# A change to a kernel

A Trainium2 kernel in Tile for eight cores. Each change is traced through the code before it is run; then its result is given, and at the end why.

## The inputs

From the reference program:

~~~python
D_MODEL = 2048
BATCH = 1
SEQ = 256
DEPTH = 1
CHUNK = 64
D_BRANCH = D_MODEL // 2
HEAD_DIM = 64
RWKV_HEADS = D_BRANCH // HEAD_DIM
ATTN_HEADS = D_BRANCH // HEAD_DIM
LORA_DECAY = 64
LORA_ICLR = 64
DECAY_SCALE = 0.606531
PAST_CHUNKS = 8
PAST = PAST_CHUNKS * CHUNK
BAND = (PAST_CHUNKS + 1) * CHUNK
REL_CLIP = 256
N_BRANCH = 2
NORM_EPS = 1e-6
GN_EPS = 64e-5
IN_SIZES = (D_BRANCH,) * 8 + (D_MODEL,) * 2
D_IN = sum(IN_SIZES)
kernel_name = "hybrid_rwkv7_chunkattn_gated_block"
_first_inputs = setup_float32
_narrow_inputs = setup_float32
~~~

The reference program's inputs, by name, type and shape, before any split over the cores:

~~~text
x: bfloat16 [1, 256, 2048]
pre_norm_g: bfloat16 [1, 2048]
post_norm_g: bfloat16 [1, 2048]
w_in: bfloat16 [1, 2048, 12288]
mu_rkv: bfloat16 [1, 3, 1024]
mu_wa: bfloat16 [1, 2, 2048]
w0: bfloat16 [1, 1024]
w1: bfloat16 [1, 2048, 64]
w2: bfloat16 [1, 64, 1024]
a0: bfloat16 [1, 1024]
a1: bfloat16 [1, 2048, 64]
a2: bfloat16 [1, 64, 1024]
k_k: bfloat16 [1, 1024]
k_a: bfloat16 [1, 1024]
r_k: bfloat16 [1, 16, 64]
ln_x_g: bfloat16 [1, 1024]
ln_x_b: bfloat16 [1, 1024]
rel_bias: bfloat16 [1, 16, 513]
w_branch_rwkv: bfloat16 [1, 1024, 2048]
w_branch_attn: bfloat16 [1, 1024, 2048]
b_merge: bfloat16 [1, 2, 2048]
w_out: bfloat16 [1, 2048, 2048]
~~~

## The kernel

This version passes the check below.

~~~python
from concourse import mybir
import concourse.bass as bass
BF = mybir.dt.bfloat16
F = mybir.dt.float32
A = mybir.AluOpType
AF = mybir.ActivationFunctionType
X = mybir.AxisListType.X
GROUPS = [list(range(8))]
DECAY = 0.606531
def input_shard_spec():
    a = ("core_a", "core_b", "hbm")
    return {
        "mu_rkv": (None, None, a),
        "w0": (None, a), "a0": (None, a), "k_k": (None, a), "k_a": (None, a),
        "ln_x_g": (None, a), "ln_x_b": (None, a),
        "w2": (None, None, a), "a2": (None, None, a),
        "r_k": (None, a, None), "rel_bias": (None, a, None),
        "w_branch_rwkv": (None, None, a), "w_branch_attn": (None, None, a),
        "b_merge": (None, None, a), "w_out": (None, None, a),
        "post_norm_g": (None, a),
    }
def kernel(tc, ins, outs):
    with tc.sbuf_pool(name="sb", bufs=1) as sb, tc.psum_pool(name="ps", bufs=1) as pp:
        with tc.manual_schedule(engines={mybir.EngineType.PE}):
            _body(tc, ins, outs, sb, pp)
def _body(tc, ins, outs, sb, pp):
    nc = tc.nc
    V, S, P, PE = nc.vector, nc.scalar, nc.gpsimd, nc.tensor
    out = outs[0]
    TAGS = {"w_r": "wr", "evr": "wr", "w_k": "wk", "eva": "wk",
            "w_qa": "wqa", "evo0": "wqa", "w_ka": "wka", "evo1": "wka"}
    def T(shape, dt, name):
        return sb.tile(shape, dt, name=name, tag=TAGS.get(name, name))
    BUFS = {"c": 2, "pj": 2, "at": 2, "inv": 2}
    def PS(tag, dt=F):
        return pp.tile([128, 512 if dt == F else 1024], dt, name=tag, tag=tag, bufs=BUFS[tag])
    def mm(o, l, r, start=True, stop=True, **k):
        PE.matmul(o, l, r, start=start, stop=stop, **k)
    gm = T([12, 512], BF, "gm")
    nc.scalar.dma_start(out=gm[0:4, :], in_=ins["pre_norm_g"][0].rearrange("(q c) -> q c", q=4))
    nc.scalar.dma_start(out=gm[4:12, :], in_=ins["mu_wa"][0].rearrange("b (q c) -> (b q) c", q=4))
    xv = ins["x"][0].rearrange("(t p) d -> p t d", p=128)
    xq = [T([128, 2, 512], BF, f"x{q}") for q in range(4)]
    w1a1 = T([128, 2, 16, 64], BF, "w1a1")
    def load_x(q):
        nc.sync.dma_start(out=xq[q][:], in_=xv[:, :, 512 * q:512 * q + 512])
    load_x(0)
    for b, n in enumerate(("w1", "a1")):
        nc.sync.dma_start(out=w1a1[:, b].rearrange("p (q i) c -> p q i c", q=4),
                          in_=ins[n][0].rearrange("(q p i) c -> p q i c", q=4, p=128))
    for q in (1, 2, 3):
        load_x(q)
    pid = nc.sync.partition_id()
    rows = T([32, 128], BF, "rows")
    w2a2 = T([128, 128], BF, "w2a2")
    tiny = [(w2a2[0:64, :], ins["w2"][0]), (w2a2[64:128, :], ins["a2"][0]), (rows[0:3, :], ins["mu_rkv"][0])]
    late = []
    for i, n in enumerate(["w0", "a0", "k_k", "k_a", "ln_x_g", "ln_x_b"]):
        (tiny if i < 2 else late).append((rows[3 + i:4 + i, :], ins[n][:, :]))
    late.append((rows[9:10, :], ins["r_k"].rearrange("o h n -> o (h n)")))
    late.append((rows[10:14, :], ins["b_merge"][0].rearrange("b (t p) -> (b t) p", p=128)))
    def load_tiny(n):
        for _ in range(n):
            o, i = tiny.pop(0)
            nc.sync.dma_start(out=o, in_=i)
    wv = ins["w_in"][0].rearrange("(q p i) c -> p q i c", q=4, p=128)
    wg = {}
    def load_w(name, j):
        wg[name] = T([128, 16, 128], BF, "w_" + name)
        for q in range(4):
            nc.sync.dma_start(out=wg[name][:, 4 * q:4 * q + 4], in_=wv[:, q, :, bass.ds(pid * 128 + j * 1024, 128)])
            if tiny:
                load_tiny(1)
    load_w("k", 1)
    load_w("v", 2)
    load_w("r", 0)
    load_w("qa", 4)
    load_w("ka", 5)
    load_w("zr", 3)
    wb = {}
    def load_m(n, j):
        wg[n] = T([128, 16, 256], BF, "w_" + n)
        for q in range(4):
            nc.sync.dma_start(out=wg[n][:, 4 * q:4 * q + 4], in_=wv[:, q, :, bass.ds(pid * 256 + 8192 + j * 2048, 256)])
    def load_b(n, key):
        wb[n] = T([128, 8, 256], BF, "wb_" + n)
        nc.sync.dma_start(out=wb[n][:], in_=ins[key][0].rearrange("(r p) c -> p r c", p=128))
    load_m("ma", 1)
    bw = T([128, 2, 384], BF, "bw")
    rb = ins["rel_bias"]
    for h in range(2):
        rbv = rb[0, h:h + 1, 1:2]
        nc.sync.dma_start(out=bw[:, h, :], in_=bass.AP(rbv.tensor, rbv.offset, [[1, 128], [1, 384]]))
    load_w("va", 6)
    load_w("za", 7)
    load_b("a", "w_branch_attn")
    load_m("mr", 0)
    load_b("r", "w_branch_rwkv")
    wo = T([128, 16, 256], BF, "wo")
    nc.sync.dma_start(out=wo[:], in_=ins["w_out"][0].rearrange("(k p) c -> p k c", p=128))
    gpb = T([128, 256], BF, "gpb")
    gpv = ins["post_norm_g"]
    nc.sync.dma_start(out=gpb[:], in_=gpv[0:1, :].to_broadcast([128, 256]))
    ones = T([128, 128], BF, "ones")
    ident = T([128, 128], BF, "ident")
    V.memset(ones[:], 1.0)
    P.affine_select(ident[:], ones[:], [[-1, 128]], A.is_equal, 0.0, base=0, channel_multiplier=1)
    I32 = mybir.dt.int32
    ti, si, xi = (T([128, 64], I32, n) for n in ("ti", "si", "xi"))
    P.iota(ti[:], [[1, 64]], base=0, channel_multiplier=0)
    P.iota(si[:], [[0, 64]], base=0, channel_multiplier=1)
    V.tensor_scalar(si[:], si[:], 63, None, A.bitwise_and)
    V.tensor_tensor(xi[:], ti[:], si[:], A.bitwise_xor)
    tf, sf, xf = (T([128, 64], F, n) for n in ("tf", "sf", "xf"))
    for o_, i_ in ((tf, ti), (sf, si), (xf, xi)):
        V.tensor_copy(o_[:], i_[:])
    mskT = T([128, 2, 64], BF, "mskT")
    V.tensor_tensor(mskT[:, 0, :], tf[:], sf[:], A.is_gt)
    V.tensor_tensor(mskT[:, 1, :], tf[:], sf[:], A.is_ge)
    V.tensor_tensor(xf[:], xf[:], mskT[:, 0, :], A.mult)
    for o, i in late:
        P.dma_start(out=o, in_=i)
    onesb = T([128, 512], BF, "onesb")
    V.memset(onesb[:], 1.0)
    onesf = T([128, 128], F, "onesf")
    V.memset(onesf[:], 1.0)
    identf = T([128, 128], F, "identf")
    V.tensor_copy(identf[:], ident[:])
    neghalf = T([128, 2], F, "neghalf")
    V.memset(neghalf[:], -0.5)
    bones = T([128, 128], BF, "bones")
    V.memset(bones[:], 0.0)
    V.memset(bones[0:64, 0:64], 1.0)
    V.memset(bones[64:128, 64:128], 1.0)
    hsel = T([128, 2], BF, "hsel")
    V.memset(hsel[:], 0.0)
    V.memset(hsel[0:64, 0:1], 1.0)
    V.memset(hsel[64:128, 1:2], 1.0)
    zeros = T([128, 128], BF, "zeros")
    V.memset(zeros[:], 0.0)
    cmat = T([128, 128], BF, "cmat")
    V.scalar_tensor_tensor(cmat[:], bones[:], -1.0 / 64, ident[:], A.mult, A.add)
    identc2 = T([128, 2, 64], BF, "identc2")
    for i in range(2):
        V.tensor_tensor(identc2[:, i], ident[:, 0:64], ident[:, 64:128], A.add)
    lev = [1, 2, 4, 8, 16, 32]
    lm = {}
    rst = T([128, 4, 65], F, "rst")
    V.memset(rst[:], 1.0)
    V.memset(rst[:, :, 0:1], 0.0)
    hT = T([128, 16, 256], BF, "hT")
    g32 = T([128, 4, 4], F, "g32")
    muwa = T([128, 2, 4, 4], BF, "muwa")
    ssq = T([128, 2, 4], F, "ssq")
    junk = T([128, 512], BF, "junk")
    junka = T([128, 512], BF, "junka")
    wd = T([128, 2, 16, 64], BF, "wd")
    lba = T([128, 257], BF, "lba")
    V.memset(lba[:, 0:1], 0.0)
    E = mybir.EngineType
    warm = T([128, 2], BF, "warm")
    S.activation(warm[:], ones[:, 0:2], AF.Tanh)
    with tc.manual_schedule(engines={E.PE, E.Activation, E.DVE}):
        wps = PS("pj")
        for _ in range(6):
            mm(wps[:, 0:512], ones[:], onesb[:])
        gps = PS("c", BF)
        gpv = gps[:, 0:48].rearrange("p (i n) -> p i n", i=4)
        for i in range(4):
            PE.transpose(gpv[:, i, :], gm[0:12, i::4], ident[0:12, 0:12])
        V.tensor_copy(g32[:], gpv[:, :, 0:4].rearrange("p i q -> p q i"))
        V.tensor_copy(muwa[:], gpv[:, :, 4:12].rearrange("p i (b q) -> p b q i", b=2))
        mu16 = muwa[:].rearrange("p b q i -> p b (q i)")
        def turn(q):
            tp = PS("c" if q % 2 else "at", BF)
            tpv = tp[:].rearrange("p (k t) -> p k t", k=4)
            for i in range(4):
                for j in range(2):
                    PE.transpose(tpv[:, i, 128 * j:128 * j + 128], xq[q][:, j, i::4], ident[:])
            na = 4 if q == 0 else 2
            for i in range(na):
                S.activation(hT[:, 4 * q + i, :], tpv[:, i, :], AF.Copy, scale=g32[:, q, i:i + 1])
            return tpv[:, na:4], na
        def turn_v(q, rest):
            tpv, na = rest
            V.tensor_tensor(hT[:, 4 * q + na:4 * q + 4, :], tpv,
                            g32[:, q, na:4].unsqueeze(2).to_broadcast([128, 4 - na, 256]), A.mult)
        def stat(e, q, j):
            xs_ = xq[q][:, j, :]
            if e is S:
                S.activation(junka[:], xs_, AF.Square, accum_out=ssq[:, j, q:q + 1])
            else:
                V.scalar_tensor_tensor(junk[:], xs_, 1.0, xs_, A.mult, A.mult, accum_out=ssq[:, j, q:q + 1])
        lp1, lp0 = PS("inv"), PS("inv")
        def lora(l, w, q):
            for k in range(4 * q, 4 * q + 4):
                for b in range(2):
                    mm(l[64 * b:64 * b + 64, 0:256], w[:, b, k, :], hT[:, k, :], start=(k == 0), stop=(k == 15))
        def warm_up(n):
            for _ in range(n):
                mm(wps[:, 0:512], ones[:], onesb[:])
        turn(0)
        warm_up(2)
        V.tensor_tensor(wd[:, 0], w1a1[:, 0], mu16[:, 0].unsqueeze(2).to_broadcast([128, 16, 64]), A.mult)
        P.tensor_tensor(wd[:, 1], w1a1[:, 1], mu16[:, 1].unsqueeze(2).to_broadcast([128, 16, 64]), A.mult)
        stat(V, 0, 0)
        turn_v(1, turn(1))
        stat(V, 0, 1)
        stat(V, 1, 0)
        lora(lp0, w1a1, 0)
        turn_v(2, turn(2))
        stat(V, 1, 1)
        stat(S, 2, 1)
        turn_v(3, turn(3))
        stat(V, 2, 0)
        stat(S, 3, 0)
        stat(S, 3, 1)
        lora(lp0, w1a1, 1)
        lora(lp1, wd, 0)
        lora(lp1, wd, 1)
        for q in (2, 3):
            lora(lp0, w1a1, q)
            lora(lp1, wd, q)
        rstd = T([128, 2], F, "rstd")
        V.tensor_reduce(rstd[:], ssq[:], X, A.add)
        V.tensor_scalar(rstd[:], rstd[:], 1.0 / 2048, 1e-6, A.mult, A.add)
        P.tensor_tensor(rstd[:], rstd[:], neghalf[:], A.pow)
        dg = T([128, 2, 128], F, "dg")
        for j in range(2):
            V.tensor_scalar(dg[:, j, :], identf[:], rstd[:, j:j + 1], None, A.mult)
    cb = {}
    for b in lev:
        cb[b] = T([128, 64], BF, f"cb{b}")
        P.tensor_scalar(cb[b][:], xf[:], float(b), None, A.is_ge)
    for b in lev:
        if b == 32:
            lm[b] = cb[b]
        else:
            lm[b] = T([128, 64], BF, f"lm{b}")
            P.tensor_tensor(lm[b][:], cb[b][:], cb[2 * b][:], A.subtract)
    rbc = T([128, 256], F, "rbc")
    def rbc_matmul():
        rps = PS("c")
        mm(rps[:, 0:256], onesf[:], dg[:].rearrange("p a b -> p (a b)"))
        S.activation(rbc[:], rps[:, 0:256], AF.Copy)
    queue = []
    def fill(n):
        while n > 0 and queue:
            try:
                n -= next(queue[0])
            except StopIteration:
                queue.pop(0)
    def drain():
        fill(1 << 20)
    def gproj(w, done, c0=0):
        ps = PS("pj")
        for k_ in range(16):
            mm(ps[:, 0:256], w[:, k_, c0:c0 + 128], hT[:, k_, :], start=(k_ == 0), stop=(k_ == 15))
            if k_ < 15:
                yield 1
        done(ps)
        yield 1
    raws, shf = {}, {}
    for n in "kvr":
        raws[n] = T([128, 257], F, "raw_" + n)
        V.memset(raws[n][:, 0:1], 0.0)
    def shifted(n):
        idx = "rkv".index(n)
        def done(ps):
            raw = raws[n]
            V.tensor_tensor(raw[:, 1:257], ps[:, 0:256], rbc[:], A.mult)
            tmp = T([128, 256], F, "tmp_" + n)
            S.activation(tmp[:], raw[:, 1:257], AF.Copy, scale=vec2[:, idx:idx + 1])
            shf[n] = T([128, 256], BF, "t_" + n)
            V.scalar_tensor_tensor(shf[n][:], raw[:, 0:256], MU(idx), tmp[:], A.mult, A.add)
        return gproj(wg[n], done)
    queue += [shifted("k")]
    fill(15)
    vps = PS("at", BF)
    PE.transpose(vps[:, 0:14], rows[0:14, :], ident[0:14, 0:14])
    vec = T([128, 14], F, "vec")
    V.tensor_copy(vec[:], vps[:, 0:14])
    MU = lambda i: vec[:, i:i + 1]
    KK, KA, LG, LB = vec[:, 5:6], vec[:, 6:7], vec[:, 7:8], vec[:, 8:9]
    vec2 = T([128, 10], F, "vec2")
    V.tensor_scalar(vec2[:, 0:3], vec[:, 0:3], -1.0, 1.0, A.mult, A.add)
    V.tensor_scalar(vec2[:, 3:5], vec[:, 3:5], 0.5, None, A.mult)
    V.tensor_scalar(vec2[:, 5:6], KA, 0.5, None, A.mult)
    V.tensor_scalar(vec2[:, 6:7], KA, -0.5, 1.0, A.mult, A.add)
    bmh = T([128, 4], F, "bmh")
    V.tensor_scalar(bmh[:], vec[:, 10:14], 0.5, None, A.mult)
    rkones = T([128, 128], BF, "rkones")
    V.tensor_scalar(rkones[:], bones[:], vec[:, 9:10], None, A.mult)
    rbc_matmul()
    lt = T([128, 256], BF, "lt")
    V.tensor_tensor(lba[:, 1:257], lp1[:, 0:256], rbc[:], A.mult)
    V.tensor_tensor(lt[:], lp0[:, 0:256], rbc[:], A.mult)
    V.tensor_tensor(lt[:], lt[:], lba[:, 0:256], A.add)
    V.tensor_tensor(lt[:], lt[:], lba[:, 1:257], A.subtract)
    lsb = T([64, 256], BF, "lsb")
    S.activation(lsb[:], lt[0:64, :], AF.Tanh)
    drain()
    k = shf["k"]
    queue += [shifted("v")]
    drain()
    v = shf["v"]
    l2 = PS("c"), PS("c")
    mm(l2[0][:, 0:256], w2a2[0:64, :], lsb[:])
    mm(l2[1][:, 0:256], w2a2[64:128, :], lt[64:128, :])
    tw = T([128, 256], F, "tw")
    ta = T([128, 256], BF, "ta")
    S.activation(tw[:], l2[0][:, 0:256], AF.Tanh, scale=0.5, bias=vec2[:, 3:4])
    S.activation(ta[:], l2[1][:, 0:256], AF.Tanh, scale=0.5, bias=vec2[:, 4:5])
    sq = T([128, 256], BF, "sq")
    S.activation(sq[:], k[:], AF.Square, scale=KK)
    kkr, kf, k2, bb = (T([128, 256], BF, n) for n in ("kkr", "kf", "k2", "bb"))
    V.tensor_scalar(kkr[:], k[:], KK, None, A.mult)
    queue += [shifted("r")]
    fill(8)
    sps = PS("at")
    for j in range(2):
        mm(sps[:, 2 * j:2 * j + 2], sq[:, 128 * j:128 * j + 128], hsel[:])
    nn = T([128, 4], F, "nn")
    V.tensor_scalar(nn[:], sps[:, 0:4], 1e-24, -2.0, A.max, A.mult)
    V.reciprocal(nn[:], nn[:])
    lw = T([128, 4, 65], F, "lw")
    V.memset(lw[:, :, 0:1], 0.0)
    V.tensor_scalar(lw[:, :, 1:65], tw[:].rearrange("p (c t) -> p c t", t=64), -DECAY / 2, -DECAY / 2, A.mult, A.add)
    L5 = T([128, 4, 65], F, "L5")
    fl = lambda t: t.rearrange("p c t -> p (c t)")
    V.tensor_tensor_scan(fl(L5[:]), fl(rst[:]), fl(lw[:]), 0.0, A.mult, A.add)
    c4 = lambda t: t.rearrange("p (c t) -> p c t", t=64)
    eP, eI, eV = (T([128, 256], BF, n) for n in ("eP", "eI", "eV"))
    PC = T([128, 4], F, "PC")
    S.activation(c4(eI[:]), L5[:, :, 1:65], AF.Exp, scale=-1.0)
    S.activation(c4(eV[:]), L5[:, :, 0:64], AF.Exp)
    V.tensor_scalar(kf[:], ta[:], vec2[:, 5:6], vec2[:, 6:7], A.mult, A.add)
    V.scalar_tensor_tensor(bb[:], ta[:], 1.0, kkr[:], A.add, A.mult)
    AR = T([128, 2, 256], BF, "AR")
    bt, kt, be, ke, rk = (T([128, 256], BF, n) for n in ("bt", "kt", "be", "ke", "rk"))
    V.tensor_tensor(bt[:], bb[:], eI[:], A.mult)
    V.tensor_tensor(AR[:, 0, :], kkr[:], eV[:], A.mult)
    qT, kT = T([128, 256], BF, "qT"), T([128, 256], BF, "kT")
    va = T([128, 2, 128], BF, "va")
    def done_q(ps):
        V.scalar_tensor_tensor(qT[:], ps[:, 0:256], 0.125, rbc[:], A.mult, A.mult)
    def done_k(ps):
        V.tensor_tensor(kT[:], ps[:, 0:256], rbc[:], A.mult)
    def gva():
        for j in range(2):
            ps = PS("pj")
            for kb in range(16):
                mm(ps[:, 0:128], hT[:, kb, 128 * j:128 * j + 128], wg["va"][:, kb, :], start=(kb == 0), stop=(kb == 15))
                if kb < 15:
                    yield 0.5
            S.activation(va[:, j, :], ps[:, 0:128], AF.Copy, scale=rstd[:, j:j + 1])
            yield 0.5
    sil = {}
    def gsilu(n):
        def done(ps):
            zs = T([128, 256], F, "zs_" + n)
            V.tensor_tensor(zs[:], ps[:, 0:256], rbc[:], A.mult)
            th = T([128, 256], F, "th_" + n)
            S.activation(th[:], zs[:], AF.Tanh, scale=0.5)
            sil[n] = T([128, 256], F, "sl_" + n)
            V.scalar_tensor_tensor(sil[n][:], th[:], 1.0, zs[:], A.add, A.mult)
        return gproj(wg[n], done)
    tg = {n: T([128, 2, 256], F, "tg" + n) for n in ("ma", "mr")}
    hg = T([128, 2, 256], F, "hg")
    def ggate(n, j):
        bi, js = (0 if n == "mr" else 1), slice(128 * j, 128 * j + 128)
        ps = PS("pj")
        pv = ps[:, 0:256].rearrange("p (c t) -> p c t", c=2)
        for ct in range(2):
            for k_ in range(16):
                mm(pv[:, ct, :], wg[n][:, k_, 128 * ct:128 * ct + 128], hT[:, k_, js], start=(k_ == 0), stop=(k_ == 15))
                if (ct, k_) != (1, 15):
                    yield 0.5
        g = T([128, 2, 128], F, f"g{n}{j}")
        V.tensor_tensor(g[:], pv, rbc[:, js].unsqueeze(1).to_broadcast([128, 2, 128]), A.mult)
        for ct in range(2):
            S.activation(tg[n][:, ct, js], g[:, ct], AF.Tanh, scale=0.5, bias=bmh[:, 2 * bi + ct:2 * bi + ct + 1])
        if n == "mr":
            V.tensor_scalar(hg[:, :, js], tg[n][:, :, js], 0.5, 0.5, A.mult, A.add)
        yield 0.5
    queue += [gproj(wg["qa"], done_q), gproj(wg["ka"], done_k), gsilu("zr"), ggate("ma", 0), ggate("ma", 1), gva(), gsilu("za"),
              ggate("mr", 0)]
    HF = [slice(0, 64), slice(64, 128)]
    def prod(l, i, tag="c"):
        pvs = []
        for h in range(2):
            ps = PS(tag)
            pv = ps[:, 0:128].rearrange("p (j t) -> p j t", j=2)
            for j in range(2):
                for f in range(2):
                    cs = slice(128 * j + 64 * f, 128 * j + 64 * f + 64)
                    mm(pv[HF[f], j, :], l[HF[h], cs], AR[HF[h], i, cs])
            pvs.append(pv)
        return pvs
    def evac(j, o, i):
        if j:
            S.activation(o, i, AF.Copy)
        else:
            V.tensor_copy(o, i)
    while "r" not in shf:
        fill(1)
    r = shf["r"]
    wps = PS("pj")
    def keep_warm(n):
        for _ in range(n):
            mm(wps[:, 0:256], ones[:], onesb[:, 0:256])
    keep_warm(4)
    pvs = prod(bt, 0)
    LabT = T([128, 2, 2, 64], BF, "LabT")
    for j in range(2):
        for h in range(2):
            n1 = nn[:, 2 * j + h:2 * j + h + 1]
            if j:
                S.activation(LabT[:, j, h, :], pvs[h][:, j, :], AF.Copy, scale=n1)
            else:
                V.tensor_scalar(LabT[:, j, h, :], pvs[h][:, j, :], n1, None, A.mult)
    LT = {}
    lab4 = LabT[:].rearrange("p j h t -> p (j h) t")
    TT1 = T([128, 2, 2, 64], BF, "TT1")
    for b in lev:
        LT[b] = T([128, 2, 2, 64], BF, f"LT{b}")
        V.tensor_tensor(LT[b][:].rearrange("p j h t -> p (j h) t"), lab4, lm[b][:].unsqueeze(1).to_broadcast([128, 4, 64]), A.mult)
        if b == 1:
            V.tensor_tensor(TT1[:].rearrange("p j h t -> p j (h t)"), LT[1][:].rearrange("p j h t -> p j (h t)"),
                            identc2[:].rearrange("p h t -> p (h t)").unsqueeze(1).to_broadcast([128, 2, 128]), A.add)
    S.activation(PC[:], L5[:, :, 64], AF.Exp)
    S.activation(c4(eP[:]), L5[:, :, 1:65], AF.Exp)
    V.tensor_tensor(k2[:], k[:], kf[:], A.mult)
    V.tensor_tensor(kt[:], k2[:], eI[:], A.mult)
    V.tensor_tensor(AR[:, 1, :], r[:], eP[:], A.mult)
    pcb = PC[:].unsqueeze(2).to_broadcast([128, 4, 64])
    P.tensor_tensor(c4(be[:]), c4(bt[:]), pcb, A.mult)
    P.tensor_tensor(c4(ke[:]), c4(kt[:]), pcb, A.mult)
    dps = {}
    for c in (1, 2):
        dps[c] = T([128, 128], BF, f"dp{c}")
        P.tensor_scalar(dps[c][:], ident[:], PC[:, c:c + 1], None, A.mult)
    P.tensor_tensor(rk[:], r[:], k2[:], A.mult)
    Wm, Bn, Kn, Vn = {}, {}, {}, {}
    LakT, LrbT, LrkT = (T([128, 2, 2, 64], BF, n) for n in ("LakT", "LrbT", "LrkT"))
    ms = lambda i: mskT[:, i, :].unsqueeze(1).to_broadcast([128, 2, 64])
    def side_lak():
        pvs = prod(kt, 0)
        for h in range(2):
            V.tensor_tensor(LakT[:, :, h, :], pvs[h], ms(0), A.mult)
    def side_nat(j):
        js = slice(128 * j, 128 * j + 128)
        tp = PS("c")
        mm(tp[:, 0:128], v[:, js], cmat[:])
        mm(tp[:, 128:256], AR[:, 0, js], ident[:])
        mm(tp[:, 256:384], ke[:, js], ident[:])
        mm(tp[:, 384:512], be[:, js], ident[:])
        W = T([128, 2, 128], BF, f"W{j}")
        kv = T([128, 2, 128], BF, f"kvn{j}")
        S.activation(kv[:, 1, :], tp[:, 0:128], AF.Copy)
        S.activation(W[:, :, 0:64], tp[:, 128:256].rearrange("p (h d) -> p h d", h=2), AF.Copy)
        V.tensor_copy(kv[:, 0, :], tp[:, 256:384])
        bn = T([128, 2, 64], BF, f"bn{j}")
        for h in range(2):
            V.tensor_scalar(bn[:, h, :], tp[:, 384 + 64 * h:448 + 64 * h], nn[:, 2 * j + h:2 * j + h + 1], None, A.mult)
        Kn[j], Vn[j] = kv[:, 0, :], kv[:, 1, :]
        Bn[j] = bn[:].rearrange("p h d -> p (h d)")
        Wm[j] = W
    def side_lv():
        for j in range(2):
            lv = PS("c")
            for h in range(2):
                for f in range(2):
                    mm(lv[HF[f], 64 * h:64 * h + 64], LakT[HF[f], j, h, :], Vn[j][HF[f], HF[h]])
            evac(j, Wm[j][:, :, 64:128], lv[:, 0:128].rearrange("p (h d) -> p h d", h=2))
    def side_lrb():
        pvs = prod(bt, 1)
        for j in range(2):
            for h in range(2):
                V.scalar_tensor_tensor(LrbT[:, j, h, :], pvs[h][:, j, :], nn[:, 2 * j + h:2 * j + h + 1], mskT[:, 1, :], A.mult, A.mult)
    def side_lrk():
        pvs = prod(kt, 1)
        for h in range(2):
            V.tensor_tensor(LrkT[:, :, h, :], pvs[h], ms(1), A.mult)
    bv = T([128, 256], F, "bv")
    def side_bonus():
        bps = PS("at")
        mm(bps[:, 0:256], rkones[:], rk[:])
        V.tensor_tensor(bv[:], bps[:, 0:256], v[:], A.mult)
    sides = [side_lak, lambda: side_nat(0), lambda: side_nat(1), side_lv, side_lrb, side_lrk, side_bonus]
    def side():
        if sides:
            sides.pop(0)()
    fill(10)
    Tc, TTc = {}, {}
    for j in range(2):
        ps = PS("inv")
        for h in range(2):
            for f in range(2):
                mm(ps[HF[f], 64 * h:64 * h + 64], TT1[HF[f], j, h, :], identc2[HF[f], 0, :])
        t1 = T([128, 2, 64], BF, f"T1_{j}")
        evac(j, t1[:], ps[:, 0:128].rearrange("p (h t) -> p h t", h=2))
        Tc[j], TTc[j] = t1[:], TT1[:, j]
    for b in lev[1:]:
        last = b == lev[-1]
        xs, xp = {}, {}
        for j in range(2):
            xp[j] = PS("inv")
            mm(xp[j][:, 0:128], ident[:], identc2[:].rearrange("p h t -> p (h t)"), stop=False)
        fill(3)
        for j in range(2):
            for h in range(2):
                for f in range(2):
                    mm(xp[j][HF[f], 64 * h:64 * h + 64], LT[b][HF[f], j, h, :], Tc[j][HF[f], h, :], start=False, stop=(h == 1))
            xs[j] = T([128, 2, 64], BF, f"X{b}_{j}")
            evac(j, xs[j][:], xp[j][:, 0:128].rearrange("p (h t) -> p h t", h=2))
        fill(4)
        if b > 2:
            side()
        for j in range(2):
            tps = PS("inv")
            for h in range(2):
                for f in range(2):
                    mm(tps[HF[f], 128 + 64 * h:192 + 64 * h], xs[j][HF[f], h, :], TTc[j][HF[f], h, :])
            if not last:
                for h in range(2):
                    for f in range(2):
                        mm(tps[HF[f], 64 * h:64 * h + 64], TTc[j][HF[f], h, :], xs[j][HF[f], h, :])
            tt = T([128, 2, 2, 64], BF, f"TTn{b}_{j}")
            if last:
                evac(j, tt[:, 1], tps[:, 128:256].rearrange("p (h t) -> p h t", h=2))
            else:
                evac(j, tt[:], tps[:, 0:256].rearrange("p (a h t) -> p a h t", a=2, h=2))
            Tc[j], TTc[j] = tt[:, 0], tt[:, 1]
        fill(2)
        if b > 2:
            side()
    PT = T([128, 2, 2, 256], BF, "PT")
    bias, prb = {}, {}
    for h in range(2):
        for j in range(2):
            n = 128 * (j + 1)
            bt_ = T([128, n], BF, f"bias{h}{j}")
            hi = 255 + 128 * j
            P.tensor_copy(bt_[:], bw[:, h, hi - n + 1:hi + 1][:, ::-1])
            P.memset(bt_[0:64, n - 64:n], -1e30)
            bias[h, j] = bt_
    def score(h, j):
        hs, n = HF[h], 128 * (j + 1)
        sp = PS("at")
        mm(sp[:, 0:n], ident[:], bias[h, j][:], stop=False)
        mm(sp[:, 0:n], qT[hs, 128 * j:128 * j + 128], kT[hs, 0:n], start=False)
        mx = T([128, 1], F, f"mx{h}{j}")
        V.tensor_reduce(mx[:], sp[:, 0:n], X, A.max, negate=True)
        pr = T([128, n], BF, f"pr{h}{j}")
        rsum = T([128, 1], F, f"rsum{h}{j}")
        S.activation(pr[:], sp[:, 0:n], AF.Exp, bias=mx[:], accum_out=rsum[:])
        V.reciprocal(rsum[:], rsum[:])
        pn = T([128, n], BF, f"pn{h}{j}")
        V.tensor_scalar(pn[:], pr[:], rsum[:], None, A.mult)
        prb[h, j] = pn
    def flip(h, j):
        n = 128 * (j + 1)
        tp = PS("inv", BF)
        for kt_ in range(j + 1):
            PE.transpose(tp[:, 128 * kt_:128 * kt_ + 128], prb[h, j][:, 128 * kt_:128 * kt_ + 128], ident[:])
        evac(j, PT[:, h, 0:j + 1, 128 * j:128 * j + 128], tp[:, 0:n].rearrange("p (k q) -> p k q", q=128))
    fill(3)
    G, H, ZT = {}, {}, {}
    flat = lambda t: t.rearrange("p h d -> p (h d)")
    for j in range(2):
        ps = PS("inv")
        for h in range(2):
            for f in range(2):
                mm(ps[HF[f], 128 * h:128 * h + 128], TTc[j][HF[f], h, :], Wm[j][HF[f], h, :])
        gh = T([128, 2, 2, 64], BF, f"GH{j}")
        evac(j, gh[:].rearrange("p a h d -> p h a d"), ps[:, 0:256].rearrange("p (h a d) -> p h a d", h=2, a=2))
        G[j], H[j] = gh[:, 0], gh[:, 1]
    while sides:
        side()
    fill(2)
    MT, St, sps_ = {}, {}, {}
    MTv = {}
    def m_t(c):
        j, rs = c // 2, HF[c % 2]
        ps = PS("inv")
        mm(ps[:, 0:128], ident[:], dps[c][:], stop=False)
        mm(ps[:, 0:128], flat(G[j][rs]), Bn[j][rs], start=False)
        MT[c] = T([128, 128], BF, f"MT{c}")
        V.tensor_tensor(MT[c][:], ps[:, 0:128], bones[:], A.mult)
    def s_local(c):
        j, rs = c // 2, HF[c % 2]
        sps_[c] = PS("c")
        mm(sps_[c][:, 0:128], Bn[j][rs], flat(H[j][rs]), stop=False)
        mm(sps_[c][:, 0:128], Kn[j][rs], Vn[j][rs], start=False, stop=(c == 0))
    def s_step(c):
        if c > 0:
            mm(sps_[c][:, 0:128], MT[c][:], St[c][:], start=False)
        St[c + 1] = T([128, 128], BF, f"St{c + 1}")
        V.tensor_tensor(St[c + 1][:], sps_[c][:, 0:128], bones[:], A.mult)
    def z_t(j):
        z = T([128, 128], BF, f"ZT{j}")
        for f in range(2):
            zp = PS("inv")
            mm(zp[:, 0:64], ident[:], AR[:, 1, 128 * j + 64 * f:128 * j + 64 * f + 64], stop=False)
            for h in range(2):
                mm(zp[HF[h], 0:64], G[j][HF[f], h, :], LrbT[HF[f], j, h, :], start=False, stop=True)
            S.activation(z[:, HF[f]], zp[:, 0:64], AF.Copy)
        ZT[j] = z
    score(0, 0)
    score(0, 1)
    s_local(0)
    s_step(0)
    m_t(1)
    s_local(1)
    m_t(2)
    fill(3)
    s_step(1)
    z_t(0)
    s_local(2)
    flip(0, 0)
    score(1, 0)
    fill(2)
    s_step(2)
    z_t(1)
    flip(0, 1)
    score(1, 1)
    fill(2)
    yr = T([128, 256], BF, "yr")
    yps = {}
    for j in range(2):
        yp = PS("c")
        yps[j] = yp
        mm(yp[:, 0:128], zeros[:], ident[:], stop=False)
        for f in range(2):
            for h in range(2):
                o = yp[HF[f], HF[h]]
                mm(o, LrkT[HF[f], j, h, :], Vn[j][HF[f], HF[h]], start=False, stop=False)
                mm(o, LrbT[HF[f], j, h, :], H[j][HF[f], h, :], start=False, stop=(j == 0 and f == 0 and h == 1))
        for f in range(2):
            c = 2 * j + f
            if c > 0:
                mm(yp[HF[f], 0:128], ZT[j][:, HF[f]], St[c][:], start=False)
    gss = T([128, 2, 2], F, "gss")
    ysq = T([128, 2, 2, 64], BF, "ysq")
    for j in range(2):
        for h in range(2):
            S.activation(ysq[:, j, h, :], yps[j][:, HF[h]], AF.Square, scale=0.125, accum_out=gss[:, j, h:h + 1])
    g4 = gss[:].rearrange("p j h -> p (j h)")
    V.tensor_scalar(g4, g4, 64e-5, None, A.add)
    P.tensor_tensor(g4, g4, neghalf[:, 0:1].to_broadcast([128, 4]), A.pow)
    yns = {}
    for j in range(2):
        yns[j] = T([128, 128], BF, f"yn{j}")
        V.tensor_scalar(yns[j][:, 0:64], yps[j][:, 0:64], gss[:, j, 0:1], None, A.mult)
        S.activation(yns[j][:, 64:128], yps[j][:, 64:128], AF.Copy, scale=gss[:, j, 1:2])
    fill(8)
    gs = T([128, 256], F, "gs")
    for j in range(2):
        js = slice(128 * j, 128 * j + 128)
        ytp = PS("inv", BF)
        PE.transpose(ytp[:, 0:128], yns[j][:], ident[:])
        if j == 0:
            while "zr" not in sil:
                fill(1)
            zr = sil["zr"]
            V.scalar_tensor_tensor(bv[:], bv[:], LB, zr[:], A.add, A.mult)
            V.tensor_scalar(gs[:], zr[:], LG, None, A.mult)
        t1 = T([128, 128], F, f"t1{j}")
        V.tensor_tensor(t1[:], ytp[:, 0:128], gs[:, js], A.mult)
        V.tensor_tensor(yr[:, js], t1[:], bv[:, js], A.add)
    evr = T([128, 8, 256], BF, "evr")
    _bcast(tc, evr, yr[:], "R p t -> S p R t", "r")
    flip(1, 0)
    flip(1, 1)
    while "za" not in sil:
        fill(1)
    fill(4)
    za = sil["za"]
    op_ = PS("at")
    for h in range(2):
        hs = HF[h]
        mm(op_[hs, 0:256], va[:, 0, hs], PT[:, h, 0, :], stop=False)
        mm(op_[hs, 128:256], va[:, 1, hs], PT[:, h, 1, 128:256], start=False)
    ya = T([128, 256], BF, "ya")
    V.scalar_tensor_tensor(ya[:], op_[:, 0:256], 0.5, za[:], A.mult, A.mult)
    eva = T([128, 8, 256], BF, "eva")
    _bcast(tc, eva, ya[:], "R p t -> S p R t", "a")
    ua = T([128, 2, 256], F, "ua")
    evms = {}
    def branch(n, ev, j):
        ps = PS("c")
        pv = ps[:, 0:256].rearrange("p (c t) -> p c t", c=2)
        for ct in range(2):
            for R in range(8):
                mm(pv[:, ct, :], wb[n][:, R, 128 * ct:128 * ct + 128], ev[:, R, 128 * j:128 * j + 128], start=(R == 0), stop=(R == 7))
        return pv
    for j in range(2):
        js = slice(128 * j, 128 * j + 128)
        drain()
        if j == 0:
            queue += [ggate("mr", 1)]
        V.scalar_tensor_tensor(ua[:, :, js], tg["ma"][:, :, js], 1.0, branch("a", eva, j), A.add, A.mult)
        ur = T([128, 2, 128], F, f"ur{j}")
        V.tensor_tensor(ur[:], branch("r", evr, j), hg[:, :, js], A.mult)
        mg = T([128, 2, 128], BF, f"mg{j}")
        V.tensor_tensor(mg[:], ur[:], ua[:, :, js], A.add)
        evms[j] = T([128, 8, 2, 128], BF, f"evm{j}")
        _bcast(tc, evms[j], mg[:], "R p c t -> S p R c t", f"m{j}")
    for j in range(2):
        evm = evms[j]
        wps = PS("c")
        for _ in range(6):
            mm(wps[:, 0:256], ones[:], onesb[:, 0:256])
        om = T([128, 258], BF, f"om{j}")
        ps = PS("at")
        for q in range(16):
            mm(ps[:, 0:256], evm[:, q // 2, q % 2, :], wo[:, q, :], start=(q == 0), stop=(q == 15))
        jk = T([128, 256], BF, f"jk{j}")
        sc = T([128, 1], F, f"sc{j}")
        S.activation(jk[:], ps[:, 0:256], AF.Square, scale=0.5, accum_out=sc[:])
        V.scalar_tensor_tensor(om[:, 0:256], ps[:, 0:256], 0.5, gpb[:], A.mult, A.mult)
        V.tensor_copy(om[:, 256:257], sc[:])
        V.tensor_tensor(om[:, 257:258], sc[:], om[:, 256:257], A.subtract)
        evo = T([128, 8, 258], BF, f"evo{j}")
        _bcast(tc, evo, om[:], "R p c -> S p R c", f"o{j}")
        tot = T([128, 1], F, f"tot{j}")
        V.tensor_reduce(tot[:], evo[:, :, 256:258], mybir.AxisListType.XY, A.add)
        V.tensor_scalar(tot[:], tot[:], 1.0 / 2048, 1e-6, A.mult, A.add)
        P.tensor_tensor(tot[:], tot[:], neghalf[:, 0:1], A.pow)
        for q in range(4):
            res = T([128, 2, 256], BF, f"res{j}{q}")
            if q % 2 == 0:
                V.tensor_scalar(res[:], evo[:, 2 * q:2 * q + 2, 0:256], tot[:], None, A.mult)
            else:
                S.activation(res[:], evo[:, 2 * q:2 * q + 2, 0:256], AF.Copy, scale=tot[:])
            fr = res[:].rearrange("p r c -> p (r c)")
            V.tensor_tensor(fr, fr, xq[q][:, j, :], A.add)
            (nc.sync if q % 2 == 0 else nc.scalar).dma_start(out=out[0, 128 * j:128 * j + 128, 512 * q:512 * q + 512], in_=fr)
def _bcast(tc, dst, src, pat, stream):
    with tc.collective(replica_groups=GROUPS, shared_outs=[dst[:]], sems=1, stream=stream) as cc:
        (s,) = cc.sems
        inc = cc.remote_dma_broadcast_einops(dst[:], src, remote_sem=s, repeat=pat)
        cc.wait_inc(s, inc, acquire=[dst[:]])
~~~

## The check

Each version is built for the chip and then run in the instruction-level simulator with its race detector on. The run must end, and the outputs must be finite and agree with the reference within bounds. A version can fail by a data race, a semaphore race, a deadlock, NaN or inf, wrong values, a read of memory that it has not written, or a refusal by the build. The simulator fills memory that was never written with NaN and refuses most reads of bytes that still belong to an earlier tile. Tile gives a tile its slot at its first write; tiles of one tag take their slots in the order in which the code first writes them, while other ready work may be reordered; a deadlock over slots is found when the kernel is built.

## Change 1, to the kernel above

~~~diff
--- before.py
+++ after.py
@@ -59,18 +59,14 @@
         (tiny if i < 2 else late).append((rows[3 + i:4 + i, :], ins[n][:, :]))
     late.append((rows[9:10, :], ins["r_k"].rearrange("o h n -> o (h n)")))
     late.append((rows[10:14, :], ins["b_merge"][0].rearrange("b (t p) -> (b t) p", p=128)))
-    def load_tiny(n):
-        for _ in range(n):
-            o, i = tiny.pop(0)
-            nc.sync.dma_start(out=o, in_=i)
+    for o, i in tiny:
+        nc.scalar.dma_start(out=o, in_=i)
     wv = ins["w_in"][0].rearrange("(q p i) c -> p q i c", q=4, p=128)
     wg = {}
     def load_w(name, j):
         wg[name] = T([128, 16, 128], BF, "w_" + name)
         for q in range(4):
             nc.sync.dma_start(out=wg[name][:, 4 * q:4 * q + 4], in_=wv[:, q, :, bass.ds(pid * 128 + j * 1024, 128)])
-            if tiny:
-                load_tiny(1)
     load_w("k", 1)
     load_w("v", 2)
     load_w("r", 0)
@@ -85,7 +81,6 @@
     def load_b(n, key):
         wb[n] = T([128, 8, 256], BF, "wb_" + n)
         nc.sync.dma_start(out=wb[n][:], in_=ins[key][0].rearrange("(r p) c -> p r c", p=128))
-    load_m("ma", 1)
     bw = T([128, 2, 384], BF, "bw")
     rb = ins["rel_bias"]
     for h in range(2):
@@ -93,6 +88,7 @@
         nc.sync.dma_start(out=bw[:, h, :], in_=bass.AP(rbv.tensor, rbv.offset, [[1, 128], [1, 384]]))
     load_w("va", 6)
     load_w("za", 7)
+    load_m("ma", 1)
     load_b("a", "w_branch_attn")
     load_m("mr", 0)
     load_b("r", "w_branch_rwkv")
@@ -172,19 +168,17 @@
         V.tensor_copy(muwa[:], gpv[:, :, 4:12].rearrange("p i (b q) -> p b q i", b=2))
         mu16 = muwa[:].rearrange("p b q i -> p b (q i)")
         def turn(q):
-            tp = PS("c" if q % 2 else "at", BF)
-            tpv = tp[:].rearrange("p (k t) -> p k t", k=4)
+            tps = PS("c", BF), PS("at", BF)
             for i in range(4):
+                tpv = tps[i // 2][:, 0:512].rearrange("p (k t) -> p k t", k=2)
                 for j in range(2):
-                    PE.transpose(tpv[:, i, 128 * j:128 * j + 128], xq[q][:, j, i::4], ident[:])
-            na = 4 if q == 0 else 2
-            for i in range(na):
-                S.activation(hT[:, 4 * q + i, :], tpv[:, i, :], AF.Copy, scale=g32[:, q, i:i + 1])
-            return tpv[:, na:4], na
-        def turn_v(q, rest):
-            tpv, na = rest
-            V.tensor_tensor(hT[:, 4 * q + na:4 * q + 4, :], tpv,
-                            g32[:, q, na:4].unsqueeze(2).to_broadcast([128, 4 - na, 256]), A.mult)
+                    PE.transpose(tpv[:, i % 2, 128 * j:128 * j + 128], xq[q][:, j, i::4], ident[:])
+            return [t[:, 0:512].rearrange("p (k t) -> p k t", k=2) for t in tps]
+        def turn_s(q, tp):
+            for i in range(2):
+                S.activation(hT[:, 4 * q + i, :], tp[0][:, i, :], AF.Copy, scale=g32[:, q, i:i + 1])
+        def turn_v(q, tp):
+            V.tensor_tensor(hT[:, 4 * q + 2:4 * q + 4, :], tp[1], g32[:, q, 2:4].unsqueeze(2).to_broadcast([128, 2, 256]), A.mult)
         def stat(e, q, j):
             xs_ = xq[q][:, j, :]
             if e is S:
@@ -199,24 +193,32 @@
         def warm_up(n):
             for _ in range(n):
                 mm(wps[:, 0:512], ones[:], onesb[:])
-        turn(0)
+        t0 = turn(0)
         warm_up(2)
+        stat(S, 0, 0)
+        turn_s(0, t0)
         V.tensor_tensor(wd[:, 0], w1a1[:, 0], mu16[:, 0].unsqueeze(2).to_broadcast([128, 16, 64]), A.mult)
         P.tensor_tensor(wd[:, 1], w1a1[:, 1], mu16[:, 1].unsqueeze(2).to_broadcast([128, 16, 64]), A.mult)
-        stat(V, 0, 0)
-        turn_v(1, turn(1))
-        stat(V, 0, 1)
-        stat(V, 1, 0)
+        turn_v(0, t0)
+        t1 = turn(1)
+        stat(S, 0, 1)
+        turn_s(1, t1)
+        turn_v(1, t1)
+        stat(S, 1, 0)
+        stat(V, 1, 1)
         lora(lp0, w1a1, 0)
-        turn_v(2, turn(2))
-        stat(V, 1, 1)
+        t2 = turn(2)
+        turn_s(2, t2)
+        turn_v(2, t2)
+        lora(lp1, wd, 0)
+        t3 = turn(3)
+        turn_s(3, t3)
+        turn_v(3, t3)
+        stat(V, 2, 0)
         stat(S, 2, 1)
-        turn_v(3, turn(3))
-        stat(V, 2, 0)
-        stat(S, 3, 0)
+        stat(V, 3, 0)
         stat(S, 3, 1)
         lora(lp0, w1a1, 1)
-        lora(lp1, wd, 0)
         lora(lp1, wd, 1)
         for q in (2, 3):
             lora(lp0, w1a1, q)
@@ -274,8 +276,6 @@
             shf[n] = T([128, 256], BF, "t_" + n)
             V.scalar_tensor_tensor(shf[n][:], raw[:, 0:256], MU(idx), tmp[:], A.mult, A.add)
         return gproj(wg[n], done)
-    queue += [shifted("k")]
-    fill(15)
     vps = PS("at", BF)
     PE.transpose(vps[:, 0:14], rows[0:14, :], ident[0:14, 0:14])
     vec = T([128, 14], F, "vec")
@@ -292,6 +292,7 @@
     rkones = T([128, 128], BF, "rkones")
     V.tensor_scalar(rkones[:], bones[:], vec[:, 9:10], None, A.mult)
     rbc_matmul()
+    queue += [shifted("k"), shifted("v"), shifted("r")]
     lt = T([128, 256], BF, "lt")
     V.tensor_tensor(lba[:, 1:257], lp1[:, 0:256], rbc[:], A.mult)
     V.tensor_tensor(lt[:], lp0[:, 0:256], rbc[:], A.mult)
@@ -299,11 +300,7 @@
     V.tensor_tensor(lt[:], lt[:], lba[:, 1:257], A.subtract)
     lsb = T([64, 256], BF, "lsb")
     S.activation(lsb[:], lt[0:64, :], AF.Tanh)
-    drain()
-    k = shf["k"]
-    queue += [shifted("v")]
-    drain()
-    v = shf["v"]
+    fill(10)
     l2 = PS("c"), PS("c")
     mm(l2[0][:, 0:256], w2a2[0:64, :], lsb[:])
     mm(l2[1][:, 0:256], w2a2[64:128, :], lt[64:128, :])
@@ -311,18 +308,6 @@
     ta = T([128, 256], BF, "ta")
     S.activation(tw[:], l2[0][:, 0:256], AF.Tanh, scale=0.5, bias=vec2[:, 3:4])
     S.activation(ta[:], l2[1][:, 0:256], AF.Tanh, scale=0.5, bias=vec2[:, 4:5])
-    sq = T([128, 256], BF, "sq")
-    S.activation(sq[:], k[:], AF.Square, scale=KK)
-    kkr, kf, k2, bb = (T([128, 256], BF, n) for n in ("kkr", "kf", "k2", "bb"))
-    V.tensor_scalar(kkr[:], k[:], KK, None, A.mult)
-    queue += [shifted("r")]
-    fill(8)
-    sps = PS("at")
-    for j in range(2):
-        mm(sps[:, 2 * j:2 * j + 2], sq[:, 128 * j:128 * j + 128], hsel[:])
-    nn = T([128, 4], F, "nn")
-    V.tensor_scalar(nn[:], sps[:, 0:4], 1e-24, -2.0, A.max, A.mult)
-    V.reciprocal(nn[:], nn[:])
     lw = T([128, 4, 65], F, "lw")
     V.memset(lw[:, :, 0:1], 0.0)
     V.tensor_scalar(lw[:, :, 1:65], tw[:].rearrange("p (c t) -> p c t", t=64), -DECAY / 2, -DECAY / 2, A.mult, A.add)
@@ -334,18 +319,35 @@
     PC = T([128, 4], F, "PC")
     S.activation(c4(eI[:]), L5[:, :, 1:65], AF.Exp, scale=-1.0)
     S.activation(c4(eV[:]), L5[:, :, 0:64], AF.Exp)
-    V.tensor_scalar(kf[:], ta[:], vec2[:, 5:6], vec2[:, 6:7], A.mult, A.add)
+    fill(6)
+    k = shf["k"]
+    sq = T([128, 256], BF, "sq")
+    S.activation(sq[:], k[:], AF.Square, scale=KK)
+    kkr, kf, k2, bb = (T([128, 256], BF, n) for n in ("kkr", "kf", "k2", "bb"))
+    V.tensor_scalar(kkr[:], k[:], KK, None, A.mult)
     V.scalar_tensor_tensor(bb[:], ta[:], 1.0, kkr[:], A.add, A.mult)
     AR = T([128, 2, 256], BF, "AR")
     bt, kt, be, ke, rk = (T([128, 256], BF, n) for n in ("bt", "kt", "be", "ke", "rk"))
     V.tensor_tensor(bt[:], bb[:], eI[:], A.mult)
     V.tensor_tensor(AR[:, 0, :], kkr[:], eV[:], A.mult)
+    fill(11)
+    sps = PS("at")
+    for j in range(2):
+        mm(sps[:, 2 * j:2 * j + 2], sq[:, 128 * j:128 * j + 128], hsel[:])
+    nn = T([128, 4], F, "nn")
+    V.tensor_scalar(nn[:], sps[:, 0:4], 1e-24, -2.0, A.max, A.mult)
+    V.reciprocal(nn[:], nn[:])
     qT, kT = T([128, 256], BF, "qT"), T([128, 256], BF, "kT")
     va = T([128, 2, 128], BF, "va")
+    ready = set()
+    def need(n):
+        while n not in ready:
+            fill(1)
     def done_q(ps):
         V.scalar_tensor_tensor(qT[:], ps[:, 0:256], 0.125, rbc[:], A.mult, A.mult)
     def done_k(ps):
         V.tensor_tensor(kT[:], ps[:, 0:256], rbc[:], A.mult)
+        ready.add("ka")
     def gva():
         for j in range(2):
             ps = PS("pj")
@@ -354,6 +356,8 @@
                 if kb < 15:
                     yield 0.5
             S.activation(va[:, j, :], ps[:, 0:128], AF.Copy, scale=rstd[:, j:j + 1])
+            if j:
+                ready.add("va")
             yield 0.5
     sil = {}
     def gsilu(n):
@@ -383,8 +387,8 @@
         if n == "mr":
             V.tensor_scalar(hg[:, :, js], tg[n][:, :, js], 0.5, 0.5, A.mult, A.add)
         yield 0.5
-    queue += [gproj(wg["qa"], done_q), gproj(wg["ka"], done_k), gsilu("zr"), ggate("ma", 0), ggate("ma", 1), gva(), gsilu("za"),
-              ggate("mr", 0)]
+    queue += [gproj(wg["qa"], done_q), gproj(wg["ka"], done_k), gva(), gsilu("zr"), gsilu("za"), ggate("ma", 0), ggate("ma", 1),
+              ggate("mr", 0), ggate("mr", 1)]
     HF = [slice(0, 64), slice(64, 128)]
     def prod(l, i, tag="c"):
         pvs = []
@@ -402,14 +406,7 @@
             S.activation(o, i, AF.Copy)
         else:
             V.tensor_copy(o, i)
-    while "r" not in shf:
-        fill(1)
-    r = shf["r"]
-    wps = PS("pj")
-    def keep_warm(n):
-        for _ in range(n):
-            mm(wps[:, 0:256], ones[:], onesb[:, 0:256])
-    keep_warm(4)
+    fill(2)
     pvs = prod(bt, 0)
     LabT = T([128, 2, 2, 64], BF, "LabT")
     for j in range(2):
@@ -424,12 +421,32 @@
     TT1 = T([128, 2, 2, 64], BF, "TT1")
     for b in lev:
         LT[b] = T([128, 2, 2, 64], BF, f"LT{b}")
-        V.tensor_tensor(LT[b][:].rearrange("p j h t -> p (j h) t"), lab4, lm[b][:].unsqueeze(1).to_broadcast([128, 4, 64]), A.mult)
-        if b == 1:
-            V.tensor_tensor(TT1[:].rearrange("p j h t -> p j (h t)"), LT[1][:].rearrange("p j h t -> p j (h t)"),
-                            identc2[:].rearrange("p h t -> p (h t)").unsqueeze(1).to_broadcast([128, 2, 128]), A.add)
+    L4 = lambda b: LT[b][:].rearrange("p j h t -> p (j h) t")
+    lmb = lambda b: lm[b][:].unsqueeze(1).to_broadcast([128, 4, 64])
+    V.tensor_tensor(L4(1), lab4, lmb(1), A.mult)
+    V.tensor_tensor(TT1[:].rearrange("p j h t -> p j (h t)"), LT[1][:].rearrange("p j h t -> p j (h t)"),
+                    identc2[:].rearrange("p h t -> p (h t)").unsqueeze(1).to_broadcast([128, 2, 128]), A.add)
+    V.tensor_tensor(L4(2), lab4, lmb(2), A.mult)
+    for b in lev[2:]:
+        P.tensor_tensor(L4(b), lab4, lmb(b), A.mult)
     S.activation(PC[:], L5[:, :, 64], AF.Exp)
     S.activation(c4(eP[:]), L5[:, :, 1:65], AF.Exp)
+    fill(4)
+    Tc, TTc = {}, {}
+    for j in range(2):
+        ps = PS("inv")
+        for h in range(2):
+            for f in range(2):
+                mm(ps[HF[f], 64 * h:64 * h + 64], TT1[HF[f], j, h, :], identc2[HF[f], 0, :])
+        t1 = T([128, 2, 64], BF, f"T1_{j}")
+        evac(j, t1[:], ps[:, 0:128].rearrange("p (h t) -> p h t", h=2))
+        Tc[j], TTc[j] = t1[:], TT1[:, j]
+    fill(2)
+    while "r" not in shf:
+        fill(1)
+    r = shf["r"]
+    v = shf["v"]
+    V.tensor_scalar(kf[:], ta[:], vec2[:, 5:6], vec2[:, 6:7], A.mult, A.add)
     V.tensor_tensor(k2[:], k[:], kf[:], A.mult)
     V.tensor_tensor(kt[:], k2[:], eI[:], A.mult)
     V.tensor_tensor(AR[:, 1, :], r[:], eP[:], A.mult)
@@ -459,10 +476,10 @@
         kv = T([128, 2, 128], BF, f"kvn{j}")
         S.activation(kv[:, 1, :], tp[:, 0:128], AF.Copy)
         S.activation(W[:, :, 0:64], tp[:, 128:256].rearrange("p (h d) -> p h d", h=2), AF.Copy)
-        V.tensor_copy(kv[:, 0, :], tp[:, 256:384])
+        S.activation(kv[:, 0, :], tp[:, 256:384], AF.Copy)
         bn = T([128, 2, 64], BF, f"bn{j}")
         for h in range(2):
-            V.tensor_scalar(bn[:, h, :], tp[:, 384 + 64 * h:448 + 64 * h], nn[:, 2 * j + h:2 * j + h + 1], None, A.mult)
+            S.activation(bn[:, h, :], tp[:, 384 + 64 * h:448 + 64 * h], AF.Copy, scale=nn[:, 2 * j + h:2 * j + h + 1])
         Kn[j], Vn[j] = kv[:, 0, :], kv[:, 1, :]
         Bn[j] = bn[:].rearrange("p h d -> p (h d)")
         Wm[j] = W
@@ -487,36 +504,26 @@
         bps = PS("at")
         mm(bps[:, 0:256], rkones[:], rk[:])
         V.tensor_tensor(bv[:], bps[:, 0:256], v[:], A.mult)
-    sides = [side_lak, lambda: side_nat(0), lambda: side_nat(1), side_lv, side_lrb, side_lrk, side_bonus]
-    def side():
-        if sides:
-            sides.pop(0)()
-    fill(10)
-    Tc, TTc = {}, {}
-    for j in range(2):
-        ps = PS("inv")
-        for h in range(2):
-            for f in range(2):
-                mm(ps[HF[f], 64 * h:64 * h + 64], TT1[HF[f], j, h, :], identc2[HF[f], 0, :])
-        t1 = T([128, 2, 64], BF, f"T1_{j}")
-        evac(j, t1[:], ps[:, 0:128].rearrange("p (h t) -> p h t", h=2))
-        Tc[j], TTc[j] = t1[:], TT1[:, j]
+    gap = {(4, 0): (side_lak, 1), (8, 0): (lambda: side_nat(0), 0), (16, 0): (lambda: side_nat(1), 0), (16, 1): (side_lv, 1),
+           (32, 0): (side_lrb, 1), (32, 1): (side_lrk, 1)}
+    def between(b, i):
+        f, n = gap.get((b, i), (None, 2))
+        if f:
+            f()
+        fill(n)
     for b in lev[1:]:
         last = b == lev[-1]
         xs, xp = {}, {}
         for j in range(2):
             xp[j] = PS("inv")
             mm(xp[j][:, 0:128], ident[:], identc2[:].rearrange("p h t -> p (h t)"), stop=False)
-        fill(3)
         for j in range(2):
             for h in range(2):
                 for f in range(2):
                     mm(xp[j][HF[f], 64 * h:64 * h + 64], LT[b][HF[f], j, h, :], Tc[j][HF[f], h, :], start=False, stop=(h == 1))
             xs[j] = T([128, 2, 64], BF, f"X{b}_{j}")
             evac(j, xs[j][:], xp[j][:, 0:128].rearrange("p (h t) -> p h t", h=2))
-        fill(4)
-        if b > 2:
-            side()
+        between(b, 0)
         for j in range(2):
             tps = PS("inv")
             for h in range(2):
@@ -532,9 +539,7 @@
             else:
                 evac(j, tt[:], tps[:, 0:256].rearrange("p (a h t) -> p a h t", a=2, h=2))
             Tc[j], TTc[j] = tt[:, 0], tt[:, 1]
-        fill(2)
-        if b > 2:
-            side()
+        between(b, 1)
     PT = T([128, 2, 2, 256], BF, "PT")
     bias, prb = {}, {}
     for h in range(2):
@@ -576,9 +581,8 @@
         gh = T([128, 2, 2, 64], BF, f"GH{j}")
         evac(j, gh[:].rearrange("p a h d -> p h a d"), ps[:, 0:256].rearrange("p (h a d) -> p h a d", h=2, a=2))
         G[j], H[j] = gh[:, 0], gh[:, 1]
-    while sides:
-        side()
-    fill(2)
+    side_bonus()
+    fill(1)
     MT, St, sps_ = {}, {}, {}
     MTv = {}
     def m_t(c):
@@ -607,8 +611,6 @@
                 mm(zp[HF[h], 0:64], G[j][HF[f], h, :], LrbT[HF[f], j, h, :], start=False, stop=True)
             S.activation(z[:, HF[f]], zp[:, 0:64], AF.Copy)
         ZT[j] = z
-    score(0, 0)
-    score(0, 1)
     s_local(0)
     s_step(0)
     m_t(1)
@@ -618,13 +620,9 @@
     s_step(1)
     z_t(0)
     s_local(2)
-    flip(0, 0)
-    score(1, 0)
     fill(2)
     s_step(2)
     z_t(1)
-    flip(0, 1)
-    score(1, 1)
     fill(2)
     yr = T([128, 256], BF, "yr")
     yps = {}
@@ -654,7 +652,10 @@
         yns[j] = T([128, 128], BF, f"yn{j}")
         V.tensor_scalar(yns[j][:, 0:64], yps[j][:, 0:64], gss[:, j, 0:1], None, A.mult)
         S.activation(yns[j][:, 64:128], yps[j][:, 64:128], AF.Copy, scale=gss[:, j, 1:2])
-    fill(8)
+    need("ka")
+    score(0, 0)
+    score(0, 1)
+    fill(6)
     gs = T([128, 256], F, "gs")
     for j in range(2):
         js = slice(128 * j, 128 * j + 128)
@@ -671,10 +672,16 @@
         V.tensor_tensor(yr[:, js], t1[:], bv[:, js], A.add)
     evr = T([128, 8, 256], BF, "evr")
     _bcast(tc, evr, yr[:], "R p t -> S p R t", "r")
+    flip(0, 0)
+    flip(0, 1)
+    score(1, 0)
+    score(1, 1)
+    while "za" not in sil:
+        fill(1)
+    fill(6)
     flip(1, 0)
     flip(1, 1)
-    while "za" not in sil:
-        fill(1)
+    need("va")
     fill(4)
     za = sil["za"]
     op_ = PS("at")
@@ -698,8 +705,6 @@
     for j in range(2):
         js = slice(128 * j, 128 * j + 128)
         drain()
-        if j == 0:
-            queue += [ggate("mr", 1)]
         V.scalar_tensor_tensor(ua[:, :, js], tg["ma"][:, :, js], 1.0, branch("a", eva, j), A.add, A.mult)
         ur = T([128, 2, 128], F, f"ur{j}")
         V.tensor_tensor(ur[:], branch("r", evr, j), hg[:, :, js], A.mult)
~~~

### Trace

1. The hunks, in order.
   - `tiny` (w2a2, `rows[0:5]`) moves from the sync queue to `nc.scalar.dma_start`, and `load_tiny` goes.
   - `load_m("ma", 1)` moves after `load_w("za", 7)`.
   - `turn` uses one "c" and one "at" bank per q instead of one bank. `turn_s` and `turn_v` split the evacuation, and the `stat` and `lora` calls are reordered.
   - `shifted("k")` no longer precedes `vps`. k, v and r are queued together, and `fill` counts replace drains.
   - The `sq`, `kkr`, `nn` and `kf` blocks move. `ready` and `need` are added, and the queue is reordered with `ggate("mr", 1)` included.
   - `keep_warm` goes. LT for levels 4 to 32 goes to GpSimd. The `Tc` start moves before the wait for r.
   - `side_nat` evacuates wholly on ACT. `sides` becomes `gap`/`between`, and `side_bonus` is called late.
   - `score`, `flip` and `need` move late.

2. Tiny loads. The list holds `w2a2[0:64]`, `w2a2[64:128]`, `rows[0:3]`, and w0, a0 at rows 3 and 4. `late` still fills rows 5 to 8, 9 and 10:14. The transpose reads `rows[0:14, :]`, so all fourteen rows have a writer ahead in code. `w2a2` is read whole by the two `l2` matmuls, after its DMAs in program order. Those are plain copies, and scalar is an HWDGE issuer in the Trainium skill's DMA page; completion is held by the semaphores Tile makes. `w_ma` is still written before `ggate("ma", 0)` is created. Closed.

3. PSUM in `turn`. Could the inner block, manual on PE, ACT and DVE, tie itself up over slots?
   - "c" has two slots: gps, t0, t1, t2, t3 in that order. "at": t0, t1, t2, t3.
   - PE order: gps, turn 0, warm, turn 1, lora(lp0,0), turn 2, lora(lp1,0), turn 3.
   - turn 1 needs gps's slot; its readers are the two `V.tensor_copy` calls, first on DVE in the block.
   - turn 2 needs t0's "c" from `turn_s(0, t0)`, second on ACT in the block behind `stat(S, 0, 0)`, which needs only x0. It also needs t0's "at" from `turn_v(0, t0)`, behind `wd[:, 0]`, which needs `muwa` and a DMA.
   - turn 3 needs `turn_s(1)` and `turn_v(1)`. Each waits only on turn 1.
   - `lora(lp1, wd, 0)` needs the GpSimd half of `wd`, which depends on `w1a1` and `muwa`.
   No wait points forward. Closed.

4. `turn` indices. `tps[i // 2][:, 0:512]` becomes `[128, 2, 256]`; i=0,1 go to the first bank at k 0,1 and i=2,3 to the second. `turn_s` writes hT rows 4q and 4q+1; `turn_v` writes 4q+2 and 4q+3 with `g32[:, q, 2:4]`. All 16 k-blocks get written. ACT now reads one bank and DVE the other, so the collision rule in the Trainium skill's PSUM page is not met by this pair. Each transpose output is an even run of 128 starting on an aligned word. Closed.

5. Statistics and lora. `stat` covers (0,0), (0,1), (1,0), (1,1), (2,0), (2,1), (3,0), (3,1): eight of eight `ssq` cells. lp0 takes q=0, 1, 2, 3 and lp1 takes q=0, 1, 2, 3, each starting at k=0 and stopping at k=15. `lora(lp0, w1a1, 0)` follows both evacuations of q=0. The two b groups sit in partitions 0:64 and 64:128, so they do not share a quadrant and `first_mm` of one leaves the other. Closed.

6. Fill counts: is `shf["k"]` present when read? `gproj` yields 1 after matmuls 0 to 14; the sixteenth `next` runs matmul 15 and `done`, then yields. `fill(10)` plus `fill(6)` gives sixteen units, so `done` has run at `k = shf["k"]`. `done` reads `rbc`, `MU` and `vec2`, all written before the queue line. `fill(11)` first exhausts k's generator, then runs v to 11; `fill(2)` makes 13; `fill(4)` finishes v with 3, pops it, and runs r once; `fill(2)` makes 3. `while "r" not in shf` carries r to 16. v precedes r, so `shf["v"]` exists. Closed.

7. Moved reads. `bb` reads `ta` and `kkr`, both earlier. `bt` and `AR[:, 0, :]` precede `prod(bt, 0)`, and `nn` precedes `LabT`. `kf` is now written just before `k2`, with its tile allocated earlier. `AR[:, 1, :]` is written after r and eP, and its first readers are `side_lrb`, `side_lrk` and `z_t`. `evac`, `TT1` and `identc2` are defined before the moved `Tc` block. `rk` is written before `side_bonus`. Closed.

8. GpSimd LT. `L4(b)`, `lab4` and `lmb(b)` are all SBUF bf16, with a broadcast like `pcb` that GpSimd already takes. The values are a mask product, so nothing changes numerically. Level 4 reads `LT[4]` on PE after the GpSimd write, a cross-engine dependency Tile follows. GpSimd does not touch PSUM here. Closed.

9. `side_nat` on ACT: `scale=nn[:, ...]` is a `[128, 1]` fp32 operand. The ScalarE page of the Trainium skill allows a per-partition scale pointer, and the source may be PSUM. All outputs are SBUF bf16. Closed.

10. `between`: are all the side results made before use?
    - (2,0), (2,1), (4,1) and (8,1) only fill 2. (4,0) makes LakT; (8,0) makes side_nat(0); (16,0) makes side_nat(1) with `fill(0)`; (16,1) runs `side_lv`, which needs LakT, `Vn[0]`, `Vn[1]` and Wm; (32,0) makes LrbT; (32,1) makes LrkT.
    - G and H read `Wm[j]` after the loop; `m_t` reads `Bn`; yp reads LrkT and LrbT.
    All come earlier. Each `prod` takes both "c" slots, and its evacuations wait only on its own matmuls. `sides` and `keep_warm` have no remaining reader. Closed.

11. Can `need` loop for ever? `done_k` adds "ka" and `gva` adds "va" at j=1, before its last yield. Queue order is qa, ka, va, zr, za, ma 0, ma 1, mr 0, mr 1. `need("ka")` advances until ka's `done`, and qa's `done` precedes it, so qT and kT are both written before `score(0, 0)`. "zr" and "za" come after va, so the `sil` loops end, and `need("va")` is already satisfied. Closed.

12. "at" and "inv" after the move. "at" is first written by PE in the order sps, side_bonus, score ×4, op_, then the output tiles. Each score bank is released by `V.tensor_reduce` and the `AF.Exp` read, neither of which waits on later PE work. `flip(h, j)` reads `prb[h, j]` after its `score`: (0,0) and (0,1) are scored before the r broadcast, and (1,0) and (1,1) before their flips. `op_` reads PT after all four flips. With j=0, `PT[:, h, 0, 0:128]` is written; with j=1, `PT[:, h, 0:2, 128:256]`. The unwritten corner `PT[:, h, 1, 0:128]` is not read. Closed.

13. Shared SBUF tags. evr takes w_r's slot, last read by r's projection (step 6). eva takes w_k's, evo0 w_qa's and evo1 w_ka's, each consumed before by steps 6 and 11. `drain()` at j=0 runs `ggate("mr", 1)`, so `hg` has both halves before either `ur`. Broadcast order r, a, m0, m1, o0, o1 is unchanged, with its own streams and semaphores. Closed.

14. Weighing. No step leaves a missing writer, a forward wait or an illegal operand. The riskiest new access is `k = shf["k"]` after exactly sixteen fill units; it is closed by `done(ps)` running inside the sixteenth `next`. Next is the slot order in the manual block, closed in step 3 by `turn_s(0, t0)` and `turn_v(0, t0)` standing ahead of anything that waits on turn 2. The forecast is that the version passes.

Verdict before the run: it passes the check (chance of passing: 90 in 100).

### Result

The version passed the check.

## Why change 1 passed

A near version read memory that it had not written, or went out of bounds:

~~~text
concourse.bass_interp.WorkerFailure: Worker process crashed during simulation: 1 (exit code 1), 2 (exit code 1), 3 (exit code 1), 4 (exit code 1), 5 (exit code 1), 6 (exit code 1), 7 (exit code 1), 8 (exit code 1)
Worker 1 raised RuntimeError: Attempt to read data for sbuf tensor kT_532 (id: 103) accessed memory that's uninitialized
(The other workers' errors are in this exception's `raised`, and on stderr.)
~~~

From that version to this one (the hunks that bear on the fault; 3 others are left out):

~~~diff
--- before.py
+++ after.py
@@ -340,8 +340,13 @@
     qT, kT = T([128, 256], BF, "qT"), T([128, 256], BF, "kT")
     va = T([128, 2, 128], BF, "va")
+    ready = set()
+    def need(n):
+        while n not in ready:
+            fill(1)
     def done_q(ps):
         V.scalar_tensor_tensor(qT[:], ps[:, 0:256], 0.125, rbc[:], A.mult, A.mult)
     def done_k(ps):
         V.tensor_tensor(kT[:], ps[:, 0:256], rbc[:], A.mult)
+        ready.add("ka")
     def gva():
         for j in range(2):
@@ -605,6 +612,4 @@
             S.activation(z[:, HF[f]], zp[:, 0:64], AF.Copy)
         ZT[j] = z
-    score(0, 0)
-    score(0, 1)
     s_local(0)
     s_step(0)
@@ -652,5 +653,8 @@
         V.tensor_scalar(yns[j][:, 0:64], yps[j][:, 0:64], gss[:, j, 0:1], None, A.mult)
         S.activation(yns[j][:, 64:128], yps[j][:, 64:128], AF.Copy, scale=gss[:, j, 1:2])
-    fill(8)
+    need("ka")
+    score(0, 0)
+    score(0, 1)
+    fill(6)
     gs = T([128, 256], F, "gs")
     for j in range(2):
~~~

The most fragile read was `kT` in `score(0, 0)`. Its only writer is `done_k`, which runs when the `ka` generator reaches its sixteenth unit, after `qa`.

After `while "r" not in shf`, the printed fills give `qa` these units: the `between` calls 2+2, 1+2, 0+2, 0+1 and 1+1 make 12; `fill(3)` makes 15; `fill(1)` after `side_bonus()` makes 16. So `qT` has just been written and `ka` has had none.

The near version called `score(0, 0)` right there, ahead of `s_local(0)`. Its matmul reads `kT[hs, 0:n]`, which no instruction had written. That fits the message exactly: it names `kT_532` as uninitialized, and not `qT`.

This version calls `need("ka")` first. By then `fill(3)`, `fill(2)` and `fill(2)` have given `ka` 7 units, and `need` pulls 9 more until `ready.add("ka")` after the write.

The rule comes from the message and the check: a matmul's read of never-written SBUF is refused. Tile orders a read after a write only where the code issues the write first. In the first kernel, `fill(10)` and 9 units per level over five levels had run `done_k` long before `score`.

The trace in hindsight. The forecast was right. Step 11 decided it: `need("ka")` advances until `done_k`, so qT and kT are written before `score(0, 0)`.

False in step 3: "Each waits only on turn 1"; `turn_s(1, t1)` also stands behind `stat(S, 0, 1)`, and `turn_v(1, t1)` behind `turn_v(0, t0)`, all earlier work.

False in step 10: "wait only on its own matmuls"; `side_lrb` also reads `nn` and `mskT`, both written earlier.

False in step 12: "in the order sps, side_bonus"; four turn banks and `vps` come before `sps`.

Step 14 ranked `k = shf["k"]` riskiest; the near run failed at `kT`. Its count of 16 is right. The pass settles the slot doubt at the build and the doubt over an unwritten read such as that of `kT` in the simulator; a chip was not run.

To carry over. Where generators advanced by `fill` counts issue the writes, and the queue or the counts change, add up the units before each reader and check that the writer's final step has run, or that a loop such as `need` forces it.
